# A change to a kernel

A Trainium2 kernel in Tile. Each change is traced through the code before it is run; then its result is given, and at the end why.

## The inputs

From the reference program:

~~~python
D_MODEL = 1024
BATCH = 1
SEQ = 512
DEPTH = 2
DEC_BATCH = 8
DEC_SEQ = 16
PAST_LEN = 256
CHUNK = 64
N_PREV_CHUNKS = 8
WINDOW = N_PREV_CHUNKS * CHUNK
BAND = (N_PREV_CHUNKS + 1) * CHUNK
N_HEADS = 8
HEAD_DIM = 64
ATTN_W = N_HEADS * HEAD_DIM
CONV_W = 512
CONV_K = 3
REL_CLIP = 128
N_REL = 2 * REL_CLIP + 1
D_FF = 2816
EPS = 1e-6
NEG_INF = -1e30
IN_COLS = 3 * CONV_W + 3 * ATTN_W + 2 * D_MODEL
kernel_name = "hybrid_shortconv_chunkband_macaron_step"
_drawn_inputs = setup_inputs
def setup_inputs(seed: int = 0) -> dict:
    key = jax.random.key(seed)
    ks = jax.random.split(key, 24)
    f32 = jnp.float32
    kv_rows = min(WINDOW, PAST_LEN)
    def nrm(k, shape, scale):
        return jax.random.normal(k, shape, f32) * scale
    def gain(k, shape):
        return 1.0 + 0.02 * jax.random.normal(k, shape, f32)
    return {
        "x_prompt": nrm(ks[0], (BATCH, SEQ, D_MODEL), 1.0),
        "x_sample": nrm(ks[1], (DEC_BATCH, DEC_SEQ, D_MODEL), 1.0),
        "cache_k": nrm(ks[2], (DEPTH, DEC_BATCH, kv_rows, N_HEADS, HEAD_DIM), 1.0),
        "cache_v": nrm(ks[3], (DEPTH, DEC_BATCH, kv_rows, N_HEADS, HEAD_DIM), 1.0),
        "state_conv": nrm(ks[4], (DEPTH, DEC_BATCH, CONV_K - 1, CONV_W), 1.0),
        "norm_ffn1": gain(ks[5], (DEPTH, D_MODEL)),
        "w_ffn1_gu": nrm(ks[6], (DEPTH, D_MODEL, 2 * D_FF), D_MODEL ** -0.5),
        "w_ffn1_down": nrm(ks[7], (DEPTH, D_FF, D_MODEL), D_FF ** -0.5),
        "norm_mix": gain(ks[8], (DEPTH, D_MODEL)),
        "w_in": nrm(ks[9], (DEPTH, D_MODEL, IN_COLS), D_MODEL ** -0.5),
        "b_gate": nrm(ks[10], (DEPTH, 2 * D_MODEL), 0.02),
        "w_conv": nrm(ks[11], (DEPTH, CONV_K, CONV_W), CONV_K ** -0.5),
        "rel_bias": nrm(ks[12], (DEPTH, N_HEADS, N_REL), 0.1),
        "w_conv_out": nrm(ks[13], (DEPTH, CONV_W, D_MODEL), CONV_W ** -0.5),
        "w_attn_out": nrm(ks[14], (DEPTH, ATTN_W, D_MODEL), ATTN_W ** -0.5),
        "w_o": nrm(ks[15], (DEPTH, D_MODEL, D_MODEL), D_MODEL ** -0.5),
        "norm_ffn2": gain(ks[16], (DEPTH, D_MODEL)),
        "w_ffn2_gu": nrm(ks[17], (DEPTH, D_MODEL, 2 * D_FF), D_MODEL ** -0.5),
        "w_ffn2_down": nrm(ks[18], (DEPTH, D_FF, D_MODEL), D_FF ** -0.5),
        "norm_final": gain(ks[19], (D_MODEL,)),
    }
def setup_inputs(seed=0):
    import zlib
    import numpy as np
    out = dict(_drawn_inputs(seed))
    spreads = {}
    factors = {'norm_ffn1': 3.304,
     'b_gate': 29.241,
     'rel_bias': 20.466,
     'norm_ffn2': 5.412,
     'norm_final': 8.049}
    for name, (base, spread) in spreads.items():
        noise = np.random.default_rng([zlib.crc32(name.encode()), seed]).standard_normal(out[name].shape)
        drawn = base * np.exp(spread * noise) if base else spread * noise
        out[name] = __import__('jax').numpy.asarray(drawn.astype(out[name].dtype))
    for name, factor in factors.items():
        out[name] = (out[name] * factor).astype(out[name].dtype)
    return out
~~~

## The kernel

This version passes the check below. Parts that the changes do not touch are left out, as marked.

~~~python
from contextlib import ExitStack
import numpy as np
import concourse.bass as bass
import concourse.tile as tile
from concourse import mybir
from concourse._compat import with_exitstack
from concourse.masks import make_identity
F32 = mybir.dt.float32
F32R = mybir.dt.float32r
AF = mybir.ActivationFunctionType
ALU = mybir.AluOpType
PSUM = bass.MemoryType.PSUM
P = 128
D = 1024
L = 2
SEQ = 512
NB = 8
TS = 16
T = SEQ + NB * TS
HT = T // 2
PAST = 256
H = 8
HD = 64
AW = H * HD
CW = 512
FF = 2816
KT = D // P
FT = FF // P
FH = FT // 2
CT = CW // P
CHUNK = 64
CLIP = 128
CH = 1024
EPS = 1e-6
NEG = -1e30
USEG = 2 + TS
NP = KT // 2
NT = T // P
FFNS = {"a0": ((4, 2, 4, 4, 4, 4), 4), "b0": ((2, 4, 4, 4, 8), 0),
        "a1": ((2, 4, 4, 4, 4, 4), 0), "b1": ((2, 4, 4, 4, 5, 3), 0)}
PARTS = slice(0, 3 * P), slice(3 * P, T)
XT4, XN6, XT7, X21, X22, X11, XT5 = range(7)
UW = 2 + SEQ + NB * USEG
O_G1, O_GM, O_G2, O_GF = 0, L * KT, 2 * L * KT, 3 * L * KT
O_BG = O_GF + KT
O_WC = O_BG + L * 2 * KT
O_ST = O_WC + L * 3 * CT
NSM = O_ST + L * CT * NB * 2
# ... lines 49 to 62 left out
def mixer_order():
    mix = lambda *rows: ("mix", rows)
    out = [("v", None)] + [mix(("q", p), ("k", p)) for p in range(AW // P)]
    for c in range(0, CT, 2):
        out += [mix(("C", c + i), ("V", c + i)) for i in range(2)] + [mix(("B", c), ("B", c + 1))]
    gates = [mix(("g", m), ("g", m + 1)) for m in range(0, 2 * KT, 2)]
    out += gates[:2] + [("co", m) for m in range(4)]
    for i, g in enumerate(gates[2:]):
        name, m = ("co", 4 + 2 * i) if i < 2 else ("ao", 2 * i - 4)
        out += [g, (name, m), (name, m + 1)]
    return out + [("o", m) for m in range(KT)]
def kinds():
    out = []
    def plain(n):
        out.extend([8] * (n // 8) + [n % 8] * (n % 8 > 0))
    def ffn(name):
        held = 0
        for what, a in ffn_order(name):
# ... lines 81 to 89 left out
            else:
                held += sum(len(js) for _, js in a)
        plain(held)
    for l in range(L):
        ffn(f"a{l}")
        held = 0
        for what, _ in mixer_order():
# ... lines 97 to 104 left out
    return out
def two(ps):
    return ps[:, :, :HT]
def halves(t):
    return t.rearrange("p (a b) -> p a b", a=2)
@with_exitstack
def trunk(ctx: ExitStack, tc: tile.TileContext, xin, wst, small, pbias, samplebias, kcache, vcache,
          yout, ko, vo, co):
    nc = tc.nc
    PE, DVE, ACT, POOL, SP = nc.tensor, nc.vector, nc.scalar, nc.gpsimd, nc.sync
    cp = ctx.enter_context(tc.tile_pool(name="cp", bufs=1))
    xp = ctx.enter_context(tc.tile_pool(name="xp", bufs=1))
    hp = ctx.enter_context(tc.tile_pool(name="hp", bufs=KT))
    wp = ctx.enter_context(tc.tile_pool(name="wp", bufs=3))
    tp = ctx.enter_context(tc.tile_pool(name="tp", bufs=4))
    sp = ctx.enter_context(tc.tile_pool(name="sp", bufs=2))
    ps = ExitStack()
    banks = {}
    def layout(name, pairs):
        ps.close()
        banks.clear()
        for tag, n in (("acc", 2 * pairs), ("pr", 4 - 4 * pairs), ("att", 4)):
            if n:
                banks[tag] = ps.enter_context(
                    tc.tile_pool(name=f"{tag}{name}", bufs=n, space=PSUM, reuse_waits="tile"))
    ORDERED = {mybir.EngineType.PE, mybir.EngineType.DVE, mybir.EngineType.Activation}
    def acc(name):
        return banks["acc"].tile([P, 2, 512], F32, tag="acc", name=name)
    def att(name):
        return banks["att"].tile([P, 512], F32, tag="att", name=name)
    def pr(name):
        return banks["pr"].tile([P, 512], F32, tag="pr", name=name)
    def tmp(name):
        return tp.tile([P, UW], F32, tag="t", name=name)[:, :T]
    def split(hi, lo, src):
        ACT.copy(hi, src)
        DVE.tensor_tensor(out=lo, in0=src, in1=hi.bitcast(F32), op=ALU.subtract)
# ... lines 142 to 151 left out
    sums, pool, spool = {}, [None], [None]
    def load(i):
        while len(raws) <= i:
            n = len(raws)
            raw = wp.tile([P, CH], F32, tag="raw", name=f"raw{n}", bufs=3)
            raws.append(raw)
            SP.dma_start(raw, wst[n])
        return raws[i]
    def add(out, a, b):
        DVE.tensor_tensor(out=out, in0=a, in1=b, op=ALU.add)
    h1, h2 = slice(0, CH // 2), slice(CH // 2, CH)
    whole = slice(0, CH)
    sources = {}
    def source(i):
        if i >= len(slabs):
            return None
        if i not in sources:
            kind, n, arg = slabs[i]
            ra = load(n)
            if kind == "plain":
                sources[i] = [(ra, slice(0, arg))]
            elif arg == 0:
                sources[i] = [(ra, whole)]
            else:
                rb = load(n + 1)
                if arg == 1 and kind == "gu":
                    st = sums[n] = pool[0].tile([P, CH], F32, tag="s65", name=f"s65_{n}", bufs=1)
# ... lines 179 to 181 left out
                elif arg == 1:
                    flush()
                    st = sums[n] = spool[0].tile([P, CH // 2], F32, tag="s6", name=f"s6_{n}", bufs=1)
# ... lines 185 to 197 left out
    def prep(i):
        if i < len(ready) or i >= len(slabs):
            return
        assert i == len(ready)
        parts = source(i)
        hi = wp.tile([P, CH], F32R, tag="whi", name=f"whi{i}", bufs=3)
        lo = wp.tile([P, CH], F32R, tag="wlo", name=f"wlo{i}", bufs=3)
        ready.append((hi, lo))
        o = 0
        for src, c in parts:
            d = slice(o, o + c.stop - c.start)
            o = d.stop
            ACT.copy(hi[:, d], src[:, c])
            pending.append((lo[:, d], src[:, c], hi[:, d]))
    def flush():
        for lo, src, hi in pending:
            DVE.tensor_tensor(out=lo, in0=src, in1=hi.bitcast(F32), op=ALU.subtract)
        pending.clear()
    used = [0]
    def slab(hold=False):
        flush()
        i = used[0]
        used[0] += 1
        while len(ready) < min(i + 2, len(slabs)):
            prep(len(ready))
            flush()
        prep(i + 2)
        if not hold:
            flush()
        return ready[i], slabs[i]
    def ahead():
        source(len(ready))
    def begin():
        prep(used[0] + 2)
    def quiet():
        used[0] += 1
        return ready[used[0] - 1]
    def chunk():
        return slab()[0]
    hold = [False]
    class Tiles:
        def __init__(self):
            self.cur = None
            self.at = self.n = 0
        def take(self):
            if self.at == self.n:
                self.cur, (kind, _, width) = slab(hold[0])
                assert kind == "plain"
                self.at, self.n = 0, width // P
            j = self.at
            self.at += 1
            return tuple(c[:, j * P : (j + 1) * P] for c in self.cur)
    tiles = Tiles()
    def soon():
        return tc.high_priority(offset=300)
    def steps(ps, ops, at=()):
        n = len(ops)
        for k, (xh, xl) in enumerate(ops):
            if k in at:
                at[k]()
            wh, wl = tiles.take()
            for j, (w, x) in enumerate(((wh, xh), (wh, xl), (wl, xh))):
                for a in range(2):
                    PE.matmul(ps[:, a, :HT], w, x[:, a * HT : (a + 1) * HT],
                              start=k == 0 and j == 0, stop=k == n - 1 and j == 2)
            yield
    def product(ps, ops, at=()):
        for _ in steps(ps, ops, at):
            pass
    def block(ps, s, half, ops, ks, start, stop):
        for kp in ks:
            w = [z[:, (half * NP + kp) * P : (half * NP + kp + 1) * P] for z in s]
            xh, xl = ops(kp)
            for j, (a, b) in enumerate(((w[0], xh), (w[0], xl), (w[1], xh))):
                PE.matmul(ps, a, b, start=start and kp == 0 and j == 0,
                          stop=stop and kp == NP - 1 and j == 2, skip_group_check=True)
    sm = cp.tile([P, NSM], F32, name="sm")
    ACT.dma_start(sm, small)
    ident = cp.tile([P, P], F32, name="ident")
    make_identity(nc, ident)
    ones = cp.tile([P, P], F32, name="ones")
    POOL.memset(ones, 1.0)
    epst = cp.tile([P, 1], F32, name="epst")
    POOL.memset(epst, EPS)
    early = cp.tile([P, 1], F32, name="early")
    less = cp.tile([P, L * KT], F32, name="less")
    POOL.tensor_scalar(out=less, in0=sm[:, O_GM : O_GM + L * KT], scalar1=-1.0, scalar2=None, op0=ALU.mult)
    x = [xp.tile([P, T], F32, name=f"x{k}") for k in range(KT)]
    for k in range(KT):
        SP.dma_start(x[k], xin[:, k, :])
        if k == 0:
            raws.append(wp.tile([P, CH], F32, tag="raw", name="raw0", bufs=3))
        if k % 2 == 0:
            c = slice(k * P, (k + 2) * P)
            SP.dma_start(raws[0][:, c], wst[0][:, c])
    def norm(name, goff, ssum):
        out = []
        for k in range(KT):
            g = sm[:, goff + k : goff + k + 1]
            hi = hp.tile([P, T], F32R, tag="hhi", name=f"hhi{name}_{k}")
            lo = hp.tile([P, T], F32R, tag="hlo", name=f"hlo{name}_{k}")
            ACT.activation(hi, x[k], AF.Copy, scale=g)
            DVE.scalar_tensor_tensor(out=lo, in0=x[k], scalar=g, in1=hi.bitcast(F32),
                                     op0=ALU.mult, op1=ALU.subtract)
            out.append((hi, lo))
        for k in range(KT):
            if k == 0:
                ACT.activation(ssum, x[k], AF.Square)
            else:
                sq = tmp(f"sq{name}_{k}")
                ACT.activation(sq, x[k], AF.Square)
                DVE.tensor_tensor(out=ssum, in0=ssum, in1=sq, op=ALU.add)
        st = Stats(name)
        st.caps = sp.tile([P, T], F32, tag="rr", name=f"caps{name}", bufs=2)
        st.rr = sp.tile([P, T], F32, tag="rr", name=f"rr{name}", bufs=2)
        def sums():
            st.sums([ssum], st.bank)
            st.roots()
            st.turn(ssum, st.r)
        def spread():
            for a in range(2):
                c = slice(a * HT, (a + 1) * HT)
                ps = pr(f"nbc{name}_{a}")[:, :HT]
                PE.matmul(ps, ones, ssum[:, c], start=True, stop=True)
                ACT.copy(st.rr[:, c], ps)
        return out, st, (sums, spread)
    class Stats:
        def __init__(self, name):
            self.name = name
            self.s = sp.tile([P, NT], F32, tag="nrms", name=f"nrms{name}", bufs=3)
            self.r = sp.tile([P, NT], F32, tag="ninv", name=f"ninv{name}", bufs=2)
        def sums(self, parts, ps):
            self.ps = ps
            for c in range(NT):
                for i, z in enumerate(parts):
                    PE.matmul(ps[:, c : c + 1], z[:, c * P : (c + 1) * P], ones[:, 0:1],
                              start=i == 0, stop=i == len(parts) - 1)
        def roots(self):
            ACT.activation(self.s, self.ps[:, :NT], AF.Sqrt, bias=epst[:, 0:1], scale=1.0 / D)
            DVE.reciprocal(self.r, self.s)
        def turn(self, out, r):
            n = out.shape[1] // P
            DVE.tensor_tensor(out=out.rearrange("p (c t) -> p c t", c=n),
                              in0=ident.unsqueeze(1).to_broadcast([P, n, P]),
                              in1=r.unsqueeze(2).to_broadcast([P, n, P]), op=ALU.mult)
    def scaled(out, ps, rr):
        DVE.tensor_tensor(out=halves(out), in0=two(ps), in1=halves(rr), op=ALU.mult)
    class Expand(Stats):
        def __init__(self, fp, name, goff, prev):
            super().__init__(name)
            self.fp, self.goff, self.prev = fp, goff, prev
            self.ssum = fp.tile([P, T], F32, tag="ssum", name=f"ssum{name}", bufs=1)
            self.rho = fp.tile([P, T], F32, tag="rho", name=f"rho{name}", bufs=1)
            self.ops, self.late = [], []
            self.sq = self.rest = self.rr = None
            self.known = False
        def final(self, m, square=True):
            kp, odd = divmod(m, 2)
            n = f"{self.name}_{kp}"
            if not odd:
                self.E = self.fp.tile([P, 3, HT], F32, name=f"xe{n}", tag="even", bufs=1)
                hi = self.fp.tile([P, 7, HT], F32R, name=f"xhi{n}", tag=f"xhi{kp}")
                lo = self.fp.tile([P, 7, HT], F32R, name=f"xlo{n}", tag=f"xlo{kp}")
                self.ops.append((hi, lo))
            else:
                O = self.fp.tile([P, 5, HT], F32, name=f"xo{n}", tag="odd", bufs=1)
            E = self.E
            hi, lo = self.ops[kp]
            end = m == KT - 1
            if square:
                self.square(m)
            g = sm[:, self.goff + m : self.goff + m + 1]
            B = O[:, 3:5] if odd else E[:, 0:3:2]
            if self.prev is None:
                DVE.tensor_scalar(out=B, in0=halves(x[m]), scalar1=g, scalar2=None, op0=ALU.mult)
            else:
                DVE.scalar_tensor_tensor(out=B, in0=halves(x[m]), scalar=g, in1=halves(self.prev.rr),
                                         op0=ALU.mult, op1=ALU.mult)
            if not odd:
                DVE.tensor_tensor(out=E[:, 1], in0=E[:, 0], in1=E[:, 2], op=ALU.subtract)
                self.flush()
                ACT.copy(hi[:, 5:7], E[:, 0:2])
                self.late.append((lo[:, 5:7], E[:, 0:2], hi[:, 5:7]))
            else:
                self.flush()
                ACT.copy(hi[:, 3:5], O[:, 3:5])
                for o, a, b in ((XN6, E[:, 1], O[:, 4]), (XT4, O[:, XN6], O[:, 3])):
                    DVE.scalar_tensor_tensor(out=O[:, o], in0=a, scalar=-1.0, in1=b,
                                             op0=ALU.mult, op1=ALU.subtract)
                DVE.tensor_tensor(out=O[:, XT7], in0=O[:, 4], in1=E[:, 2], op=ALU.subtract)
                self.late.append((lo[:, 3:5], O[:, 3:5], hi[:, 3:5]))
                self.flush()
                def rest():
                    ACT.copy(hi[:, 0:3], O[:, 0:3])
                    self.late.append((lo[:, 0:3], O[:, 0:3], hi[:, 0:3]))
                    if end:
                        self.flush()
                self.rest = rest
                if not end:
                    rest()
            if m == KT - 2:
                self.sq6 = self.sq
            elif not end:
                self.add()
        def flush(self):
            for lo, src, hi in self.late:
                DVE.tensor_tensor(out=lo, in0=src, in1=hi.bitcast(F32), op=ALU.subtract)
            self.late.clear()
        def weights(self, m):
            if m == KT - 3:
                source(used[0] + 3)
            elif m == KT - 1:
                self.flush()
                ahead()
                flush()
                begin()
        def square(self, m):
            if m == 0:
                ACT.activation(self.ssum, x[0], AF.Square)
            else:
                self.sq = tmp(f"sq{self.name}_{m}")
                ACT.activation(self.sq, x[m], AF.Square)
        def add(self):
            if self.sq is not None:
                add(self.ssum, self.ssum, self.sq)
            self.sq = None
        def total(self, ps):
            self.sums([self.ssum], ps)
        def root(self):
            ACT.activation(self.s, self.ps[:, :NT], AF.Sqrt, bias=epst[:, 0:1], scale=1.0 / D)
        def diagonal(self):
            DVE.reciprocal(self.r, self.s)
            if self.prev is not None:
                DVE.tensor_tensor(out=self.r, in0=self.r, in1=self.prev.s, op=ALU.mult)
            self.turn(self.ssum, self.r)
        def spread(self, ps):
            for a in range(2):
                c = slice(a * HT, (a + 1) * HT)
                PE.matmul(ps[a], ones, self.ssum[:, c], start=True, stop=True)
            for a in range(2):
                ACT.copy(self.rho[:, a * HT : (a + 1) * HT], ps[a])
            ACT.activation(early, epst, AF.Silu)
            self.known = True
        def inverse(self):
            self.rr = sp.tile([P, T], F32, tag="rr", name=f"rr{self.name}", bufs=2)
            DVE.tensor_tensor(out=self.rr, in0=self.rho, in1=self.prev.rr, op=ALU.mult)
    def opening(fp, name, goff, n, put, tails):
# ... lines 445 to 447 left out
        whi, wlo = (wp.tile([P, CH], F32R, tag=f"w{t}", name=f"w{t}0", bufs=3) for t in ("hi", "lo"))
        ready.append((whi, wlo))
        for k in range(KT):
            g = sm[:, goff + k : goff + k + 1]
            hi = hp.tile([P, T], F32R, tag="hhi", name=f"hhi{name}_{k}")
            lo = hp.tile([P, T], F32R, tag="hlo", name=f"hlo{name}_{k}")
            ACT.activation(hi, x[k], AF.Copy, scale=g)
            c = slice(k * P, (k + 2) * P)
            if k % 2 == 0:
                ACT.copy(whi[:, c], raws[0][:, c])
# ... lines 458 to 465 left out
        us, gs, ps = [], [], []
        def out(i):
            j, up = divmod(i, 2)
            if not up:
# ... lines 470 to 473 left out
                else:
                    ACT.copy(halves(gs[j]), two(ps[i]))
                return
            u = tmp(f"u{name}_{j}") if j > 1 else sp.tile([P, T], F32, tag="rr", name=f"u{name}_{j}", bufs=2)
# ... lines 478 to 481 left out
            else:
                ACT.copy(halves(u), two(ps[i]))
        def begun():
            ex.total(att(f"nps{name}"))
            ex.root()
            ex.diagonal()
        at = {2: {4: begun}, 3: {1: lambda: ex.spread([att(f"nbc{name}_{a}")[:, :HT] for a in range(2)])}}
        for i in range(2 * n):
            ps.append(acc(f"po{name}_{i}"))
            product(ps[i], h, at.get(i, {}))
            if i > 1:
                out(i - 1)
# ... lines 494 to 518 left out
        def parts(j, u):
            hi = hp.tile([P, T], F32R, tag="hhi", name=f"ahi{name}_{j}")
            lo = hp.tile([P, T], F32R, tag="hlo", name=f"alo{name}_{j}")
            split(hi, lo, u)
            put(j, (hi, lo))
# ... lines 524 to 528 left out
        def new(i):
            return bank(f"m{i}{n}")[:, :HT]
        def mul(ps, s, half, x, start):
            for ks in (range(NP // 2), range(NP // 2, NP)):
                block(ps, s, half, x, ks, start, True)
                yield
        def weights():
            with tc.high_priority(offset=150):
                return chunk()
# ... lines 538 to 564 left out
    def gate_up(fp, n, ex, first, turned, tails, put, j):
        pa, pb, pc = (att(f"p{i}{n}")[:, :HT] for i in "abc")
        def cap(name):
            return fp.tile([P, HT], F32, tag="cap", name=f"{name}{n}", bufs=4)
        def mul(ps, s, half, x, ks, start, stop):
            block(ps, s, half, lambda kp: tuple(z[:, x] for z in ex.ops[kp]), ks, start, stop)
        every, most, end = range(NP), range(NP - 1), range(NP - 1, NP)
        g, u = tmp(f"g{n}"), tmp(f"u{n}")
        t1, t2 = slice(0, HT), slice(HT, T)
        c1, u2, c5 = (cap(f"{i}_") for i in ("c1", "u2", "c5"))
        rho = ex.rho
        if first:
# ... lines 577 to 603 left out
            s2 = quiet()
            prep(len(ready))
            flush()
            def third():
                mul(pc, s2, 1, X22, every, False, True)
                add(u[:, t2], pc, u2)
            if new:
                third()
                ex.total(acc(f"nps{n}")[:, 0])
                ex.root()
                ex.diagonal()
                prep(len(ready))
            mul(pa, s2, 0, XT7, every, False, True)
            add(g[:, t2], pa, c5)
            flush()
            if new:
                nbc = acc(f"nbc{n}")
                ex.spread([nbc[:, a, :HT] for a in range(2)])
            DVE.tensor_tensor(out=g[:, t2], in0=g[:, t2], in1=rho[:, t2], op=ALU.mult)
            if not new:
                third()
                prep(len(ready))
                flush()
            s3 = slab(True)[0]
# ... lines 628 to 655 left out
        DVE.tensor_tensor(out=g[:, t1], in0=pa, in1=rho[:, t1], op=ALU.mult)
        ACT.activation(g, g, AF.Silu, scale=-1.0)
        flush()
        def tail():
            begin()
            DVE.tensor_tensor(out=g, in0=g, in1=rho, op=ALU.mult)
            DVE.tensor_tensor(out=u, in0=u, in1=g, op=ALU.mult)
            flush()
            hi = hp.tile([P, T], F32R, tag="hhi", name=f"ahi{n}")
            lo = hp.tile([P, T], F32R, tag="hlo", name=f"alo{n}")
            split(hi, lo, u)
            put(j, (hi, lo))
            ahead()
        tails.append(tail)
        if first and turned:
            tails.append(ex.inverse)
    def ffn(name, fp, ex, goff, after, end=False):
# ... lines 673 to 679 left out
        for what, a in ffn_order(name):
            if what in ("std", "cut"):
                continue
            if what == "gu":
                turned = after is not None and not end
                gate_up(fp, f"{name}_{a}", ex, a == plain, turned, tails, act.__setitem__, a)
                continue
            js = a[0][1]
            if js[0] == last or len(a) * len(js) >= KT:
                for t in tails:
                    t()
                tails.clear()
            if after is not None and js[0] == last:
                nxt = nxt or after()
            if end and js[0] == last:
                nxt.all([act[j] for j in js])
                break
            for m, js in a:
                pd = acc(f"pd{name}_{js[0]}_{m}")
                product(pd, [act[j] for j in js])
                done = nxt and m == KT - 1
                if nxt:
                    nxt.weights(m)
                DVE.scalar_tensor_tensor(out=halves(x[m]), in0=two(pd), scalar=0.5,
                                         in1=halves(x[m]), op0=ALU.mult, op1=ALU.add)
                if not done:
                    flush()
# ... lines 707 to 712 left out
    def mixer(l, after):
        with tc.tile_pool(name=f"yp{l}", bufs=1, reuse_waits="tile") as yp, \
             tc.tile_pool(name=f"op{l}", bufs=1, reuse_waits="tile") as op:
            yas = yp.tile([P, CT, T], F32, name=f"ya{l}")
            h, st, stats = norm(f"m{l}", O_GM + l * KT, yas[:, 0, :])
            rr = st.rr
            ycp = [yp.tile([P, 2, T], F32, name=f"yc{l}_{c}") for c in range(CT // 2)]
            ycs = [z[:, i] for z in ycp for i in range(2)]
            spool[0] = op
            ops = Operands(l, op, h, ycs, [yas[:, c, :] for c in range(1, CT)])
            t1, t2 = slice(0, HT), slice(HT, T)
            cs = st.caps[:, t1], st.caps[:, t2], op.tile([P, HT], F32, name=f"c5{l}")
            gates = {}
            def sigmoid(g, m, scale=1.0):
                bg = O_BG + l * 2 * KT + m
                ACT.activation(g, g, AF.Sigmoid, bias=sm[:, bg : bg + 1], scale=scale)
            layout(f"a{l}", 0)
            with tc.tile_pool(name=f"mp{l}", bufs=2, reuse_waits="tile") as mp:
                cn = mp.tile([P, CT, 2 * (1 + NB)], F32, name=f"cn{l}", bufs=1)
                rr2 = mp.tile([P, T], F32, name=f"rr2{l}", bufs=1)
                def pair(n, *given):
                    return seven(f"{l}_{n}", pr, ops.X, *cs, *given)
                def upper(u):
                    return lambda pb: add(u[:, t1], pb, cs[0]), lambda pc: add(u[:, t2], pc, cs[1])
                def lower(g, scale=-1.0):
                    def by(c, src):
                        DVE.scalar_tensor_tensor(out=g[:, c], in0=src, scalar=scale, in1=rr[:, c],
                                                 op0=ALU.mult, op1=ALU.mult)
                    def second(pa):
                        add(g[:, t2], pa, cs[2])
                        by(t2, g[:, t2])
                    return second, lambda pa: by(t1, pa)
                def both(n, u, g, third, last, scale=-1.0):
                    (up1, up2), (lo2, lo1) = upper(u), lower(g, scale)
                    def end1(pc):
                        up2(pc)
                        third()
                    def end2(pa):
                        lo1(pa)
                        last()
                    return pair(n, up1, lo2, end1, end2)
                def gate_pair(m):
                    u, g = gates[m], gates[m + 1] = tmp(f"g{l}_{m}"), tmp(f"g{l}_{m + 1}")
                    def third():
                        DVE.tensor_tensor(out=u, in0=u, in1=rr, op=ALU.mult)
                        sigmoid(u, m)
                    return both(f"g{m}", u, g, third, lambda: sigmoid(g, m + 1))
                def others():
                    DVE.tensor_tensor(out=rr2, in0=rr, in1=rr, op=ALU.mult)
                    for c in range(0, CT, 2):
                        for i in range(c, c + 2):
                            yield from conv(l, i, pair, upper, cs[2], rr2, cn, ycs[i])
                        u, g = tmp(f"b{l}_{c}"), tmp(f"b{l}_{c + 1}")
                        def third():
                            DVE.tensor_tensor(out=u, in0=u, in1=rr, op=ALU.mult)
                            DVE.tensor_tensor(out=ycs[c], in0=ycs[c], in1=u, op=ALU.mult)
                        def last():
                            DVE.tensor_tensor(out=ycs[c + 1], in0=ycs[c + 1], in1=g, op=ALU.mult)
                        yield from both(f"b{c}", u, g, third, last)
                    POOL.dma_start(co[l], cn)
                    yield from gate_pair(0)
                with tc.manual_schedule(engines={mybir.EngineType.PE}):
                    attention(l, h, st, stats, ops, mp, yas, ycp, both, others())
            layout(f"g{l}", 1)
            with tc.tile_pool(name=f"gp{l}", bufs=1, reuse_waits="tile") as gp, \
                 tc.manual_schedule(engines=ORDERED):
                hold[0] = True
                mo = outputs(l, gp, ops.X, st, cs, ycs, yas, sigmoid, gates)
        ex = after(st)
        with tc.manual_schedule(engines=ORDERED):
            hold[0] = True
            for m in range(KT):
                po = acc(f"po{l}_{m}")
                product(po, mo)
                ex.weights(m)
                DVE.tensor_tensor(out=halves(x[m]), in0=two(po), in1=halves(x[m]), op=ALU.add)
                if m < KT - 1:
                    flush()
                ex.final(m)
        return ex
    class Operands:
        def __init__(self, l, pool, h, first, second):
            self.l, self.h = l, h
            self.ts = [tuple(pool.tile([P, 3, HT], F32R, name=f"t{i}{l}_{kp}") for i in ("hi", "lo"))
                       for kp in range(NP)]
            self.a = [halves(z) for z in first]
            self.b = [halves(second[kp % len(second)]) for kp in range(NP)]
            t1, t2 = slice(0, HT), slice(HT, T)
            of_h = lambda odd, c: lambda kp: tuple(z[:, c] for z in h[2 * kp + odd])
            made = lambda i: lambda kp: tuple(z[:, i] for z in self.ts[kp])
            self.X = {"11": of_h(0, t1), "T5": of_h(0, t2), "21": of_h(1, t1), "22": of_h(1, t2),
                      "N6": made(0), "T7": made(1), "T4": made(2)}
        def gains(self, kp):
            e, o = (O_GM + self.l * KT + k for k in (2 * kp, 2 * kp + 1))
            return sm[:, e : e + 1], sm[:, o : o + 1], less[:, o - O_GM : o - O_GM + 1]
        def minus(self, out, a, s, b):
            DVE.scalar_tensor_tensor(out=out, in0=a, scalar=s, in1=b, op0=ALU.mult, op1=ALU.subtract)
        def parts(self, hi, lo, z):
            ACT.copy(hi, z)
            DVE.tensor_tensor(out=lo, in0=z, in1=hi.bitcast(F32), op=ALU.subtract)
        def early(self, kp):
            a, b = self.a[kp], self.b[kp]
            ge, _, no = self.gains(kp)
            ACT.activation(b[:, 1], x[2 * kp][:, HT:], AF.Copy, scale=ge)
            self.minus(a[:, 1], x[2 * kp][:, :HT], ge, b[:, 1])
            self.minus(a[:, 0], x[2 * kp + 1][:, HT:], no, a[:, 1])
            self.parts(*(z[:, 0] for z in self.ts[kp]), a[:, 0])
        def late(self, kp):
            a, b = self.a[kp], self.b[kp]
            _, go, no = self.gains(kp)
            self.minus(b[:, 0], x[2 * kp + 1][:, HT:], go, b[:, 1])
            self.minus(b[:, 1], x[2 * kp + 1][:, :HT], no, a[:, 0])
            self.parts(*(z[:, 1:3] for z in self.ts[kp]), b)
        def t5(self, kp):
            self.parts(*(z[:, HT:] for z in self.h[2 * kp]), self.a[kp][:, 1])
    def outputs(l, gp, X, st, cs, ycs, yas, sigmoid, gates):
        rr, t1, t2 = st.rr, slice(0, HT), slice(HT, T)
        spare = [gp.tile([P, 2, T], F32, name=f"mm{l}_{i}") for i in range(2)]
        mm = ycs + [spare[i // 2][:, i % 2] for i in range(CT)]
        X11, X21, X22, XN6, XT5, XT7, XT4 = (X[i] for i in ("11", "21", "22", "N6", "T5", "T7", "T4"))
        c1, u2, c5 = cs
        every = range(NP)
        def gate_pair(m, then=None):
            n = f"{l}_{m}"
            pa, pb, pc = (att(f"q{i}{n}")[:, :HT] for i in "abc")
            u, g = gates[m], gates[m + 1] = tmp(f"g{n}"), tmp(f"g{n}_1")
            s0 = quiet()
# ... lines 840 to 868 left out
        def parts(pool, tag, name, src):
            hi, lo = (pool.tile([P, T], F32R, tag=f"{tag}{i}", name=f"{name}{i}") for i in ("hi", "lo"))
            split(hi, lo, src)
            return hi, lo
        def out(m, y, then=None):
            py = acc(f"py{l}_{m}")
            product(py, y)
            if then:
                then()
            g = gates[m]
            if m < KT:
                DVE.tensor_tensor(out=halves(mm[m]), in0=two(py), in1=halves(g), op=ALU.mult)
            else:
                DVE.tensor_tensor(out=halves(g), in0=two(py), in1=halves(g), op=ALU.mult)
                add(mm[m - KT], mm[m - KT], g)
            flush()
        yc, ya, mo = [], [], []
        def take(y, name, srcs):
            for c, src in enumerate(srcs):
                y.append(parts(gp, f"y{c}", f"{name}{l}_{c}", src))
        def give(ms):
            for m in ms:
                mo.append(parts(hp, "h", f"m{l}_{m}", mm[m]))
        gate_pair(2, lambda: take(yc, "yc", ycs))
        for m in range(4):
            out(m, yc)
        for m in range(4, 2 * KT, 2):
            gate_pair(m, (lambda: take(ya, "ya", [yas[:, c, :] for c in range(CT)])) if m == KT else None)
            y = yc if m < KT else ya
            last = m == 2 * KT - 2
            out(m, y, (lambda: give(range(3))) if last else None)
            out(m + 1, y, (lambda: give(range(3, 6))) if last else None)
        give(range(6, KT))
        return mo
    def attention(l, h, norms, stats, ops, mp, yas, ycp, both, others):
        rr = norms.rr
        npair = H // 2
        nt = T // P
        NQ = SEQ // P
        KS = PAST + TS
        bd = mp.tile([P, NB, npair, 2 * TS], F32, name=f"bd{l}", bufs=1)
        POOL.memset(bd, 0.0)
        ks = mp.tile([P, npair, NB * TS], F32, name=f"ks{l}", bufs=1)
        qa, ka = {}, {}
        def qk(p):
            q = qa[p] = mp.tile([P, T], F32, name=f"q{l}_{p}", tag="q")
            k = ka[p] = mp.tile([P, T], F32, name=f"k{l}_{p}", tag="k")
            def queries():
                DVE.scalar_tensor_tensor(out=q, in0=q, scalar=HD ** -0.5, in1=rr, op0=ALU.mult, op1=ALU.mult)
                for e in range(2):
                    r = slice(e * HD, (e + 1) * HD)
                    POOL.tensor_copy(bd[r, :, p, e * TS : (e + 1) * TS],
                                     q[r, SEQ:].rearrange("p (b t) -> p b t", b=NB))
            def keys():
                POOL.dma_start(ko[l, :, p, :], k)
                POOL.tensor_copy(ks[:, p, :], k[:, SEQ:])
            return both(f"qk{p}", q, k, queries, keys)
        def work():
            for p in range(1, npair):
                yield from qk(p)
            yield from others
        def fill(n):
            for _ in range(n):
                next(stream, None)
        rc = norms.r
        norms.bank = pr(f"nps{l}")
        pv = [att(f"pv{l}_{i}") for i in range(nt - 1)] + [pr(f"pv{l}_{nt - 1}")]
        for c in range(KT // 2):
            wh, wl = chunk()
            for kk in range(2):
                if (c, kk) in ((2, 0), (3, 1)):
                    stats[c - 2]()
                xh, xl = h[2 * c + kk]
                for t in range(nt):
                    for j, (w, xx) in enumerate(((wh, xh), (wh, xl), (wl, xh))):
                        PE.matmul(pv[t], xx[:, t * P : (t + 1) * P],
                                  w[:, kk * AW : (kk + 1) * AW],
                                  start=c == 0 and kk == 0 and j == 0,
                                  stop=c == KT // 2 - 1 and kk == 1 and j == 2)
        vs = [mp.tile([P, AW], F32, name=f"v{l}_{t}", bufs=1) for t in range(nt)]
        for t in (nt - 1, *range(nt - 1)):
            ACT.activation(vs[t], pv[t], AF.Copy, scale=rc[:, t : t + 1])
            POOL.dma_start(vo[l, t], vs[t])
        vnew = vs[NQ]
        for make, kp in ((ops.early, 0), (ops.early, 1), (ops.early, 2), (ops.late, 0), (ops.early, 3),
                         (ops.late, 1), (ops.late, 2), (ops.late, 3)):
            make(kp)
        for i, _ in enumerate(qk(0)):
            if i == 3:
                for kp in range(NP):
                    ops.t5(kp)
        stream = work()
        offs = [sum(P * (i + 1) for i in range(n)) for n in range(NQ)]
        weights = {}
        def scores(p):
            heads = [2 * p + e for e in range(2)]
            bias, ss, st = [], [], []
            for hh in heads:
                n = f"{l}_{hh}"
                bias.append(mp.tile([P, SEQ], F32, name=f"bias{n}", tag="bias"))
                POOL.dma_start(bias[-1], pbias[l, hh])
                POOL.memset(bias[-1][0:CHUNK, SEQ - CHUNK :], NEG)
                ss.append(mp.tile([P, offs[-1] + SEQ], F32, name=f"s{n}", tag="s") if p % 2
                          else ycp[hh % 2].rearrange("p a t -> p (a t)"))
                st.append(mp.tile([P, 4, NQ], F32, name=f"st{n}", tag="st", bufs=4))
            for rows in ((0, 2), (3,), (1,)):
                pss = [(pr if rows == (1,) else att)(f"pss{l}_{hh}_{rows[0]}") for hh in heads]
                spans, o = [], 0
                for i in rows:
                    spans.append((i, slice(o, o + (i + 1) * P)))
                    o = spans[-1][1].stop
                for i, c in spans:
                    for e in range(2):
                        r = slice(e * HD, (e + 1) * HD)
                        PE.matmul(pss[e][:, c], qa[p][r, i * P : (i + 1) * P], ka[p][r, : (i + 1) * P],
                                  start=True, stop=True)
                for i, c in spans:
                    for e in range(2):
                        w = (i + 1) * P
                        with soon():
                            DVE.tensor_tensor_reduce(
                                out=ss[e][:, offs[i] : offs[i] + w], in0=pss[e][:, c],
                                in1=bias[e][:, SEQ - w :], scale=1.0, scalar=NEG, op0=ALU.add,
                                op1=ALU.max, accum_out=st[e][:, 0, i : i + 1])
            for e, hh in enumerate(heads):
                weigh(hh, ss[e], st[e])
        def weigh(hh, s, st):
            parts = [(offs[i], (i + 1) * P) for i in range(NQ)]
            softmax(s, st, parts)
            for i, (o, w) in enumerate(parts):
                ACT.activation(s[:, o : o + w], s[:, o : o + w], AF.Copy, scale=st[:, 3, i : i + 1])
            weights[hh] = s
        def values(p):
            pt = [mp.tile([P, offs[-1] + SEQ], F32, name=f"pt{l}_{2 * p + e}", tag="pt") for e in range(2)]
            at = [sum(P * (NQ - i) for i in range(j)) for j in range(NQ)]
            def turn(j, e):
                w = (NQ - j) * P
                s = weights[2 * p + e]
                ptp = att(f"ptp{l}_{2 * p + e}_{j}")[:, :w]
                for i in range(j, NQ):
                    PE.transpose(ptp[:, (i - j) * P : (i - j + 1) * P],
                                 s[:, offs[i] + j * P : offs[i] + (j + 1) * P], ident)
                with soon():
                    (ACT.copy if e else DVE.tensor_copy)(pt[e][:, at[j] : at[j] + w], ptp)
            for j in range(NQ):
                for e in range(2):
                    turn(j, e)
                if j % 2:
                    yield
            py = att(f"py{l}_{p}")
            for j in range(NQ):
                for e in range(2):
                    hh = 2 * p + e
                    PE.matmul(py[e * HD : (e + 1) * HD, j * P :], vs[j][:, hh * HD : (hh + 1) * HD],
                              pt[e][:, at[j] : at[j] + (NQ - j) * P], start=j == 0, stop=j == NQ - 1)
            ACT.copy(yas[:, p, 0:SEQ], py)
# ... lines 1025 to 1039 left out
        sbias = mp.tile([P, KS], F32, name=f"sbias{l}", bufs=1)
        POOL.dma_start(sbias, samplebias[l])
        G = 4
        held, ptx = {}, [None]
        def sscores(b):
            n = f"{l}_{b}"
            kcs = []
            for e, tag in enumerate("qk"):
                kc = mp.tile([P, T], F32, name=f"kc{n}_{e}", tag=tag)
                kcs.append(kc[:, : npair // 2 * KS].rearrange("p (a k) -> p a k", k=KS))
                SP.dma_start(kcs[e][:, :, :PAST], kcache[l, b, :, e * npair // 2 : (e + 1) * npair // 2])
            vraw = mp.tile([P, offs[-1] + SEQ], F32, name=f"vc{n}", tag="s")
            vraw = vraw[:, : 2 * AW].rearrange("p (a k) -> p a k", a=2)
            SP.dma_start(vraw, vcache[l, b])
            rows = slice(b * TS, (b + 1) * TS)
            vn = mp.tile([P, SEQ], F32, name=f"vn{n}", tag="bias")[:TS, :AW]
            SP.dma_start(vn, vnew[rows])
            for e, kc in enumerate(kcs):
                POOL.tensor_copy(kc[:, :, PAST:], ks[:, e * npair // 2 : (e + 1) * npair // 2, rows])
            pss = att(f"spss{n}")[:, :KS]
            for p in range(npair):
                PE.matmul(pss[32 * p : 32 * p + 32], bd[:, b, p, :], kcs[2 * p // npair][:, p % (npair // 2), :],
                          start=True, stop=True)
            box = mp.tile([P, offs[-1] + SEQ], F32, name=f"ss{n}", tag="pt")
            s = box[:, :KS]
            st = mp.tile([P, 4, NQ], F32, name=f"sst{n}", tag="st", bufs=4)
# ... lines 1066 to 1070 left out
        def svalues(b):
# ... lines 1072 to 1075 left out
            pn, yx = (box[:n, KS + o * P : KS + (o + 1) * P] for n, o in ((TS, 2), (P, 3)))
            ptp = att(f"sptp{n}")
            for j in range(2):
                PE.transpose(ptp[:, j * P : (j + 1) * P], s[:, j * P : (j + 1) * P], ident)
            PE.transpose(ptp[:TS, 2 * P : 3 * P], s[:, PAST:], ident)
            with soon():
                ACT.copy(pt, ptp[:, : 2 * P].rearrange("p (a b) -> p a b", a=2))
                DVE.tensor_copy(pn, ptp[:TS, 2 * P : 3 * P])
            yield
            pys = att(f"spy{n}")[:, :P]
            for j, (w, v) in enumerate(((pn, vn), (pt[:, 0], vraw[:, 0]), (pt[:, 1], vraw[:, 1]))):
                for p in range(npair):
                    r = slice(32 * p, 32 * p + 32)
                    PE.matmul(pys[r], w[:, r], v[:, p * P : (p + 1) * P], start=j == 0, stop=j == 2)
            with soon():
                ACT.activation(yx, pys, AF.Copy, scale=st[:, 3, 0:1])
            yield
            if b % G == 0:
                ptx[0] = att(f"ptx{n}")
            PE.transpose(ptx[0][:, (b % G) * P : (b % G + 1) * P], yx, ident)
            if b % G == G - 1:
                c0 = SEQ + (b + 1 - G) * TS
                for e in range(2):
                    r = slice(e * HD, (e + 1) * HD)
                    with soon():
                        (ACT.copy if e else DVE.tensor_copy)(
# ... lines 1102 to 1116 left out
    def softmax(s, st, parts):
        n = len(parts)
        with soon():
            DVE.tensor_scalar(out=st[:, 1, :n], in0=st[:, 0, :n], scalar1=-1.0, scalar2=None, op0=ALU.mult)
        for i, (o, w) in enumerate(parts):
            ACT.activation(s[:, o : o + w], s[:, o : o + w], AF.Exp, bias=st[:, 1, i : i + 1],
                           accum_out=st[:, 2, i : i + 1])
        with soon():
            DVE.reciprocal(st[:, 3, :n], st[:, 2, :n])
    def conv(l, c, pair, upper, c5, rr2, cn, y):
        n = f"{l}_{c}"
        t1, t2 = slice(0, HT), slice(HT, T)
        ct = tmp(f"ct{n}")
        u = tp.tile([P, UW], F32, name=f"u{n}", tag="t")
# ... lines 1131 to 1133 left out
        def minus(out, a, b):
            DVE.scalar_tensor_tensor(out=out, in0=a, scalar=-1.0, in1=b, op0=ALU.mult, op1=ALU.mult)
        def third(pc):
            half(pc)
            DVE.tensor_tensor(out=ct, in0=ct, in1=rr2, op=ALU.mult)
            minus(u[:, 2 + HT : 2 + SEQ], y[:, HT:SEQ], ct[:, HT:SEQ])
            minus(us[:, :, 2:], samp(y), samp(ct))
        POOL.memset(u[:, 0:2], 0.0)
        o = O_ST + (l * CT + c) * NB * 2
        POOL.tensor_copy(us[:, :, 0:2], sm[:, o : o + NB * 2].rearrange("p (b t) -> p b t", b=NB))
        yield from pair(f"cv{c}", first, lambda pa: add(y[:, t2], pa, c5), third,
                        lambda pa: minus(u[:, 2 : 2 + HT], pa, ct[:, t1]))
        POOL.tensor_copy(cn[:, c, 0:2], u[:, SEQ : SEQ + 2])
# ... lines 1147 to 1155 left out
    class Final:
        def __init__(self):
            self.st = Stats("f")
            self.ssum = [pool[0].tile([P, c.stop - c.start], F32, tag=t, name=f"fsum{a}", bufs=1)
                         for a, (c, t) in enumerate(zip(PARTS, ("ssum", "rho")))]
        def all(self, ops):
            ws = [[tiles.take() for _ in ops] for m in range(KT)]
            flush()
            rr = sp.tile([P, PARTS[0].stop], F32, tag="rr", name="frr", bufs=2)
            A, B = PARTS
            for m in range(KT):
                self.product(0, m, ops, ws[m])
                self.take(0, m, m < KT - 1)
            ends = self.ssum[0], self.sq
            for m in range(KT):
                self.product(1, m, ops, ws[m])
                if m == 1:
                    self.ps = att("npsf0")[:, : A.stop // P]
                    for b in range(A.stop // P):
                        for i, z in enumerate(ends):
                            PE.matmul(self.ps[:, b : b + 1], z[:, b * P : (b + 1) * P], ones[:, 0:1],
                                      start=i == 0, stop=i == 1)
                    self.root(0)
                if m == 4:
                    ACT.copy(rr, self.spread(0))
                if m == 5:
                    self.ps = acc("npsf1")[:, :, 0]
                    self.add(self.ssum[1], True)
                if m > 4:
                    self.add(self.sq)
                self.take(1, m, m < 4)
                if m == 2:
                    self.turn(0)
# ... lines 1189 to 1198 left out
            for k in range(KT):
                self.out(k, B, ps)
        def product(self, a, m, ops, ws):
            n = PARTS[a].stop - PARTS[a].start
            self.pd = att(f"pdf{a}_{m}")[:, :n]
            for k, ((xh, xl), (wh, wl)) in enumerate(zip(ops, ws)):
                for j, (w, z) in enumerate(((wh, xh), (wh, xl), (wl, xh))):
                    PE.matmul(self.pd, w, z[:, PARTS[a]], start=k == 0 and j == 0,
                              stop=k == len(ops) - 1 and j == 2)
        def take(self, a, m, added):
            xm = x[m][:, PARTS[a]]
            DVE.scalar_tensor_tensor(out=xm, in0=self.pd, scalar=0.5, in1=xm, op0=ALU.mult, op1=ALU.add)
            self.sq = self.ssum[a] if m == 0 else tmp(f"sqf{a}_{m}")[:, : xm.shape[1]]
            ACT.activation(self.sq, xm, AF.Square)
            if m and added:
                add(self.ssum[a], self.ssum[a], self.sq)
        def add(self, z, start=False, stop=False):
            for b in range(2):
                PE.matmul(self.ps[:, b : b + 1], z[:, b * P : (b + 1) * P], ones[:, 0:1],
                          start=start, stop=stop)
        def root(self, a):
            cs = slice(PARTS[a].start // P, PARTS[a].stop // P)
            ACT.activation(self.st.s[:, cs], self.ps, AF.Sqrt,
                           bias=epst[:, 0:1], scale=1.0 / D)
        def turn(self, a):
            cs = slice(PARTS[a].start // P, PARTS[a].stop // P)
            DVE.reciprocal(self.st.r[:, cs], self.st.s[:, cs])
            self.st.turn(self.ssum[a], self.st.r[:, cs])
        def spread(self, a):
            ps = att(f"nbcf{a}")[:, : PARTS[a].stop - PARTS[a].start]
            PE.matmul(ps, ones, self.ssum[a], start=True, stop=True)
            return ps
        def out(self, k, c, rr):
            DVE.scalar_tensor_tensor(out=x[k][:, c], in0=x[k][:, c], scalar=sm[:, O_GF + k : O_GF + k + 1],
                                     in1=rr, op0=ALU.mult, op1=ALU.mult)
            (ACT if c == PARTS[1] and k % 2 else SP).dma_start(yout[:, k, c], x[k][:, c])
    fp = ExitStack()
    def open_pool(name):
        pool[0] = fp.enter_context(tc.tile_pool(name=name, bufs=1, reuse_waits="tile"))
# ... lines 1238 to 1245 left out
        def after(st):
            open_pool(f"fp{l}")
            return Expand(pool[0], f"b{l}", O_G2 + l * KT, st)
# ... lines 1249 to 1257 left out
def _cols(w):
    k, m = w.shape
    return w.reshape(k // P, P, m // P, P).transpose(2, 0, 1, 3)
def _stream(i):
    def chunks(tiles):
        if not tiles:
            return np.zeros((0, P, CH), np.float32)
        t = np.concatenate([z.reshape(-1, P, P) for z in tiles])
        t = np.concatenate([t, np.zeros((-len(t) % 8, P, P), t.dtype)])
        return t.reshape(-1, 8, P, P).transpose(0, 2, 1, 3).reshape(-1, P, CH)
# ... lines 1268 to 1310 left out
    def cols(a):
        return a.reshape(-1, P).T
# ... lines 1313 to 1324 left out
_OUTS = {
# ... lines 1326 to 1330 left out
def kernel(**inputs):
# ... lines 1332 to 1335 left out
    for name, a in _layout(inputs).items():
        a = np.ascontiguousarray(a)
        arrays[f"in_{name}"] = a
        args.append(nc.dram_tensor(f"in_{name}", a.shape, mybir.dt.from_np(a.dtype), kind="ExternalInput").ap())
    for name, shape in _OUTS.items():
        args.append(nc.dram_tensor(f"out_{name}", shape, F32, kind="ExternalOutput").ap())
# ... lines 1342 to 1361 left out
~~~

## The check

Each version is built for the chip and then run in the instruction-level simulator with its race detector on. The run must end, and the outputs must be finite and agree with the reference within bounds. A version can fail by a data race, a semaphore race, a deadlock, NaN or inf, wrong values, a read of memory that it has not written, or a refusal by the build. The simulator fills memory that was never written with NaN and refuses most reads of bytes that still belong to an earlier tile. Tile gives a tile its slot at its first write; tiles of one tag take their slots in the order in which the code first writes them, while other ready work may be reordered; a deadlock over slots is found when the kernel is built.

## Change 1, to the kernel above

~~~diff
--- before.py
+++ after.py
@@ -257,9 +257,9 @@
                 at[k]()
             wh, wl = tiles.take()
             for j, (w, x) in enumerate(((wh, xh), (wh, xl), (wl, xh))):
-                for a in range(2):
-                    PE.matmul(ps[:, a, :HT], w, x[:, a * HT : (a + 1) * HT],
-                              start=k == 0 and j == 0, stop=k == n - 1 and j == 2)
+                for i, a, c in ((0, 0, slice(0, HD)), (0, 1, slice(HD, P)), (1, 1, slice(0, HD)), (1, 0, slice(HD, P))):
+                    PE.matmul(ps[:, a, :HT], w[c], x[c, a * HT : (a + 1) * HT],
+                              start=k == 0 and j == 0 and i == 0, stop=k == n - 1 and j == 2 and i == 1)
             yield
     def product(ps, ops, at=()):
         for _ in steps(ps, ops, at):
~~~

### Trace

1. There is one hunk, inside `steps`. The loop `for a in range(2)` made two matmuls per `(w, x)` pair, each contracting 128 partitions. It becomes four matmuls, each contracting 64: `(i, a, c)` = (0, 0, rows 0-63), (0, 1, rows 64-127), (1, 1, rows 0-63), (1, 0, rows 64-127). Touched: PSUM tile `ps` (tag "acc", `[P, 2, 512]`), the weights `w` and the operand `x`, now sliced on partitions, and the `start`/`stop` flags. No pool, tag or semaphore is named.

2. Shapes. T = 512 + 128 = 640 and HT = 320. `w[c]` is `[64, 128]`, `x[c, a*HT:(a+1)*HT]` is `[64, 320]`, and the output `ps[:, a, :HT]` is `[128, 320]`. 320 fp32 values fit one 512-value bank. Start partitions are 0 and 64, and both operands share `c`, so their row positions match. HD = 64 and P = 128 are module constants. The names `i`, `a`, `c` are local to `steps` and shadow nothing read later. Shapes and operands hold.

3. Is every product term still summed? Bank a=0 receives rows 0-63 (i=0) and rows 64-127 (i=1). Bank a=1 receives rows 64-127 (i=0) and rows 0-63 (i=1). For each of the three j values both halves arrive once per bank, so the arithmetic is complete.

4. Do the flags start and close each bank's group once? At k=0, j=0 the i=0 matmul of bank 0 and the i=0 matmul of bank 1 carry `start`. Each is the first issued into its own bank. The i=1 matmuls do not clear. At k=n-1, j=2 only the i=1 matmuls carry `stop`, and they are last in their banks. With M = 128 all four quadrants are covered. The flags are right, provided the writes do not coincide.

5. Which matmuls may coincide? The contraction rows select the row tile: rows 0-63 are row tile 0 and rows 64-127 are row tile 64. The Trainium skill's TensorE page says that matmuls in distinct row groups run concurrently, with starts about 4 ns apart. Its completion order holds for program order, but the spans overlap.

6. First trip, k=0, j=0, calling the matmuls m1 to m4:
 m1: row tile 0, bank 0.
 m2: row tile 64, bank 1.
 m3: row tile 0, bank 1.
 m4: row tile 64, bank 0.
 m1 with m2 uses different banks, and so does m3 with m4. That pairing is clean.

7. What of m2 followed by m3? Both write `ps[:, 1, :HT]`, the same 128 partitions and 320 columns of one bank, from different row tiles. m3 needs row tile 0, which m1 leaves slightly before m2 ends, since m2 began later. m3 can therefore begin while m2 is still writing bank 1.

8. The next seam is m4 of j=0 and m1 of j=1. m4 writes bank 0 from row tile 64, and m1 writes bank 0 from row tile 0. It is the same overlap in the other bank. A middle trip (say k=3, j=1) has the seams m2/m3 and m4/next m1 again. The last trip, k=n-1, j=2, still has m2/m3. With n = KT = 8, as in the mixer's `product(po, mo)`, there are 24 groups of four, hence 24 m2/m3 seams and 23 between groups.

9. Does anything separate them? The diff adds no wait, and all four instructions are on `PE`. Tile gives two TensorE instructions on one bank queue order only, which does not suffice across row tiles of one tiling mode in one bank and quadrant. `tc.manual_schedule(engines=ORDERED)` likewise fixes order of issue, not completion. The Trainium skill's PSUM page states that different row tiles cannot access one PSUM bank at the same time and that software must synchronise them. Its measurement is a `PSUM_COLLISION` at four or more fp32 columns, and here there are 320.

10. Comparison with `scores`, which also contracts 64 rows: there e=0 writes `pss[0]` and e=1 writes `pss[1]`, so each row tile keeps its own bank. The changed loop swaps banks between row tiles, so that separation is absent.

11. Remaining places. `product` serves `opening`, the ffn down product, the mixer's output and `out`; parts of `opening` and `ffn` are left out, but the printed calls suffice. The DVE reads of `two(pd)` follow all PE writes through Tile's waits. No slot count changes, so no new slot wait arises.

12. Forecast: sums, flags and shapes come out correct, and no build rule shown refuses the 64-row operands. The one fault, present in every `product` call, is unordered writes from two row tiles into one PSUM bank, as at m2/m3 and at each group seam. The expected first failure is a race report of that bank conflict.

Verdict before the run: it fails with a data race (chance of passing: 10 in 100).

### Result

The version failed with a data race.

~~~text
PsumBankConflict: PSUM bank conflict (core 0): PE WRITE(poa0_0_166) and the earlier PE WRITE(poa0_0_166) both use PSUM bank 1, partitions 0-31, and nothing orders them: the earlier instruction is PE instruction #2 and engine PE is only synchronized with PE instructions through #0. PSUM collision: two Tensor Engine matmuls from different row tiles (stationary operands at SBUF partitions 64 and 0, tiling mode 64x128) write the same PSUM bank quadrant (partitions 0-127 and 0-127) without ordering. The PE array runs different row tiles of one tiling mode concurrently; on trn2 this is NRT error 1004 (PSUM_COLLISION) at 4 or more fp32 columns per matmul and silently wrong sums at 1-2 columns.
Prior Instruction I-179 :  PE Matmult out=[dt.float32@poa0_0_166_set+512:[[1024, 128], [1, 320]]] in=[dt.float32r@hhia0_0_126_set+41280:[[640, 64], [1, 320]], dt.float32r@whi0_124_set+65536:[[1024, 64], [1, 128]]] start_tensor_calc=True stop_tensor_calc=False tile_size=(64, 128) tile_position=(64, 0) 
Current Instruction I-180 :  PE Matmult out=[dt.float32@poa0_0_166_set+512:[[1024, 128], [1, 320]]] in=[dt.float32r@hhia0_0_126_set+320:[[640, 64], [1, 320]], dt.float32r@whi0_124_set:[[1024, 64], [1, 128]]] start_tensor_calc=False stop_tensor_calc=False tile_size=(64, 128) tile_position=(0, 0) 
~~~

## Trying a fix

Step 7 found it: I-179 is m2, rows 64-127, and I-180 is m3, rows 0-63, both on bank 1 of `poa0_0_166`, with PE synchronized only through #0. Each exchange of row tiles within one bank here needs a completed-write wait or an explicit drain; `steps` serves every `product`, including step 8's seam.

~~~diff
--- before.py
+++ after.py
@@ -257,8 +257,14 @@
                 at[k]()
             wh, wl = tiles.take()
-            for j, (w, x) in enumerate(((wh, xh), (wh, xl), (wl, xh))):
-                for i, a, c in ((0, 0, slice(0, HD)), (0, 1, slice(HD, P)), (1, 1, slice(0, HD)), (1, 0, slice(HD, P))):
-                    PE.matmul(ps[:, a, :HT], w[c], x[c, a * HT : (a + 1) * HT],
-                              start=k == 0 and j == 0 and i == 0, stop=k == n - 1 and j == 2 and i == 1)
+            for i in range(2):
+                if i:
+                    for a in range(2):
+                        DVE.tensor_copy(early, ps[:, a, 0:1])
+                for j, (w, x) in enumerate(((wh, xh), (wh, xl), (wl, xh))):
+                    for a in range(2):
+                        r = (a + i + k) % 2
+                        c = slice(r * HD, (r + 1) * HD)
+                        PE.matmul(ps[:, a, :HT], w[c], x[c, a * HT : (a + 1) * HT],
+                                  start=k == 0 and j == 0 and i == 0, stop=j == 2, skip_group_check=True)
             yield
     def product(ps, ops, at=()):
~~~

Each step exchanges row tiles once; the parity of `k` carries the pairing into the next step. At the exchange DVE reads both banks after their writes, and the next PE writes wait for those reads. `early` is an existing tile that is never read, so no space is added. The risks are the repeated `stop` with a later accumulation, which `block` also uses, and the added DVE waits in the ordered schedule. Neither looks likely to fail. Chance of passing: 80 in 100.

The patched version passed the check.

The run confirms that the simulator sees the row-tile exchanges in `steps` as ordered, and it accepts the repeated `stop`; the patched version was not run on a chip. The patch cures the fault and keeps the 64-row split. It gives up the overlap at one exchange per step, 8 for 8 operands, where PE waits for DVE. That `early` is never read rests partly on left-out lines.

## Why change 1 failed

The deciding rule stands in the message and on the Trainium skill's PSUM page: different row tiles may not write one bank at once, and software must synchronise them. Before the change, each matmul in `steps` contracted all 128 rows, so a bank had one row tile and PE queue order was enough.

A chip would be harmed: at 320 fp32 columns the skill's measurement of such writes is error 1004, at four columns or more. Not run on a chip here.

The trace in hindsight. The forecast was right. Steps 7 and 9 decided it, and both hold. Recounted: 8 times 3 is 24 groups, with 24 m2/m3 seams and 23 between groups; the failing run did not reach the seams of step 8, since the check stopped at the first pair. The reported pair lies in the first ffn's opening, whereas step 8 counted on `product(po, mo)`; `opening` is partly left out, but its `product(ps[i], h, at.get(i, {}))` is printed. Step 10's contrast with `scores` holds. The patched version ran every `product` with the split kept and passed: for 8 operands it has 8 exchanges of row tiles, each made in both banks behind DVE reads, where the failing version had 47 unordered seams of one bank each.

To carry over. When a matmul's contraction is split into row tiles, list for each PSUM bank which row tiles write it in succession; two different row tiles of one tiling mode on one bank and quadrant need more than PE queue order between them.
